# A change to a kernel

A Trainium2 kernel in Tile. Each change is traced through the code before it is run; then its result is given, and at the end why.

## The inputs

From the reference program:

~~~python
D_MODEL = 1024
BATCH = 1
SEQ = 512
DEPTH = 1
DEC_BATCH = 1
DEC_SEQ = 32
PAST_LEN = 1024
CHUNK = 64
D_HEAD = 64
H_A = 6
H_B = 6
H_M = 4
D_A = H_A * D_HEAD
D_B = H_B * D_HEAD
D_M = H_M * D_HEAD
D_MIX = D_A + D_B + D_M
A_LEFT_CHUNKS = 8
A_WINDOW = A_LEFT_CHUNKS * CHUNK
REL_CLIP = 256
H_IDX = 8
D_IDX = 32
TOPK_MAX = 256
N_MEM = 256
Q_BLOCK = 128
ROPE_THETA = 10000.0
EPS = 1e-6
ATTN_SCALE = D_HEAD ** -0.5
COL_SIZES = (D_A, D_A, D_A, D_A, D_B, D_B, D_B, D_B, D_M, D_M, H_IDX * D_IDX, D_IDX, H_IDX)
IN_COLS = sum(COL_SIZES)
kernel_name = 'hymba_chunk_band_dsa_memory_step'
_drawn_inputs = setup_inputs
def setup_inputs(seed: int = 0) -> dict:
    key = jax.random.key(seed)
    ks = jax.random.split(key, 18)
    nrm = lambda k, shape, scale=1.0: jax.random.normal(k, shape, jnp.float32) * scale
    a_rows = min(A_WINDOW, PAST_LEN)
    return {
        'x_prompt': nrm(ks[0], (BATCH, SEQ, D_MODEL)),
        'x_sample': nrm(ks[1], (DEC_BATCH, DEC_SEQ, D_MODEL)),
        'mem_prompt': nrm(ks[2], (BATCH, N_MEM, D_MODEL)),
        'cache_a_k': nrm(ks[3], (DEPTH, DEC_BATCH, a_rows, H_A, D_HEAD)),
        'cache_a_v': nrm(ks[4], (DEPTH, DEC_BATCH, a_rows, H_A, D_HEAD)),
        'cache_b_k': nrm(ks[5], (DEPTH, DEC_BATCH, PAST_LEN, H_B, D_HEAD)),
        'cache_b_v': nrm(ks[6], (DEPTH, DEC_BATCH, PAST_LEN, H_B, D_HEAD)),
        'cache_b_kidx': nrm(ks[7], (DEPTH, DEC_BATCH, PAST_LEN, D_IDX)),
        'cache_mem_k': nrm(ks[8], (DEPTH, DEC_BATCH, N_MEM, H_M, D_HEAD)),
        'cache_mem_v': nrm(ks[9], (DEPTH, DEC_BATCH, N_MEM, H_M, D_HEAD)),
        'norm_mix_g': 1.0 + nrm(ks[10], (DEPTH, D_MODEL), 0.02),
        'w_in': nrm(ks[11], (DEPTH, D_MODEL, IN_COLS), D_MODEL ** -0.5),
        'rel_bias_a': nrm(ks[12], (DEPTH, H_A, 2 * REL_CLIP + 1), 0.1),
        'norm_mem_g': 1.0 + nrm(ks[13], (DEPTH, D_MODEL), 0.02),
        'w_mem_kv': nrm(ks[14], (DEPTH, D_MODEL, 2 * D_M), D_MODEL ** -0.5),
        'w_out': nrm(ks[15], (DEPTH, D_MIX, D_MODEL), D_MIX ** -0.5),
        'norm_final_g': 1.0 + nrm(ks[16], (D_MODEL,), 0.02),
    }
def setup_inputs(seed=0):
    import zlib
    import numpy as np
    out = dict(_drawn_inputs(seed))
    spreads = {}
    factors = {'cache_a_k': 2.917,
     'norm_mix_g': 2.881,
     'rel_bias_a': 8.0,
     'norm_mem_g': 2.729,
     'norm_final_g': 2.857}
    for name, (base, spread) in spreads.items():
        noise = np.random.default_rng([zlib.crc32(name.encode()), seed]).standard_normal(out[name].shape)
        drawn = base * np.exp(spread * noise) if base else spread * noise
        out[name] = __import__('jax').numpy.asarray(drawn.astype(out[name].dtype))
    for name, factor in factors.items():
        out[name] = (out[name] * factor).astype(out[name].dtype)
    return out
~~~

## The kernel

This version passes the check below. Parts that the changes do not touch are left out, as marked.

~~~python
import heapq
from contextlib import ExitStack
import concourse.bass as bass
import concourse.tile as tile
from concourse import mybir
from concourse.masks import make_identity
from concourse._compat import with_exitstack
F32 = mybir.dt.float32
F32R = mybir.dt.float32r
BF16 = mybir.dt.bfloat16
AF = mybir.ActivationFunctionType
ALU = mybir.AluOpType
AX = mybir.AxisListType
PSUM = bass.MemoryType.PSUM
P = 128
S = 512
T = 32
N = S + T
D = 1024
NM = 256
PAST = 1024
NK = 8
NT = S // P
QA, KA, VA, GA, QB, KB, VB, GB, QM, GM, QI = 0, 384, 768, 1152, 1536, 1920, 2304, 2688, 3072, 3328, 3584
EPS = 1e-6
BIG = 1e30
TAKEN = -3e38
TOPK_P = 128
TOPK_S = 256
WV = (0, 2)
START = "wxwxwxwtwwrrrrwwrmmrr"
# ... lines 32 to 38 stand in the diff
        self.ready, self.used = {}, {}
        self.boxes = {}
        self.tables = {"exp": (AF.Exp, AF.Tanh)}
        self.table = None
        self.tasks = []
        self.seq = 0
        self.margin = 0.3
        self.time = 0.0
        self.window, self.busy, self.slow = 0.0, 0.0, True
        self.warm = None
    def cost(self, eng, op, outs, ins, kw):
        if eng == "PE":
            w = 1 if ins[0].dtype in (F32R, BF16) else 2 if op == "transpose" else 4
            n = outs[0].free_size() * w / 2400.0
            if op == "matmul" and ins[0].dtype == F32R:
                return 0.003 + max(n, 0.104)
            if "tile_position" in kw:
                return 0.04 + n * (0.25 if outs[0].shape[0] == T else 0.5)
            return 0.003 + n
        n = max(x.free_size() for x in outs[:1] + ins[:1])
        chip = ins and ins[0].space != PSUM
        if eng == "DVE":
            if op == "tensor_scalar" and chip and outs[0].dtype == F32 and "accum_out" not in kw:
                return 0.13 + n / 1920.0
            return (0.13 if op == "scalar_tensor_tensor" and chip else 0.07) + n / 960.0
        if eng == "ACT":
            t = 0.05 + 0.045 * bool(chip) + n / 1200.0 + (0.19 if "accum_out" in kw else 0)
            for table, fs in self.tables.items():
                if kw.get("func") in fs and self.table != table:
                    self.table = table
                    t += 1.3
            return t
        return 0.15 + n * (0.0034 if op == "tensor_scalar" else 0.0021)
    @staticmethod
    def lag(of, to):
        if of == to or of is None:
            return 0.127 if to == "DVE" else 0.09 if to == "POOL" else 0.0
        return 0.95 if of == "SP" else 0.26 if to == "PE" else 0.2 if of == "PE" else 0.06 if of == "POOL" else 0.15
    def box(self, x):
        key = (x.tensor.name, x.ap, x.offset)
        if key not in self.boxes:
# ... lines 80 to 85 left out
            for d in range(len(shape)):
                lo.append(at // step[d])
# ... lines 88 to 102 left out
    def had(self, x, eng=None):
# ... lines 104 to 106 left out
        return max((t + (self.lag(by, eng) if eng else 0.0) for w, t, by in self.ready.get(x.tensor.name, ())
                    if all(p[0] < q[1] and q[0] < p[1] for p, q in zip(w, b))), default=0.0)
# ... lines 109 to 117 left out
    def op(self, eng, op, outs, ins, kw):
# ... lines 119 to 132 left out
        for x in outs:
# ... lines 134 to 137 left out
            w[:] = [e for e in w if not all(q[0] <= p[0] and p[1] <= q[1] for p, q in zip(e[0], b))]
            w.append((b, end, eng))
        for x in outs + ins:
            n = x.tensor.name
            self.used[n] = max(end, self.used.get(n, 0.0))
    def now(self):
        return max(self.clk["PE"], self.time)
# ... lines 145 to 148 left out
    def soon(self):
        return self.now() + 0.25
    def spawn(self, gen):
        self.push(self.now(), gen)
# ... lines 153 to 155 left out
    def task(self):
        self.time, _, gen = heapq.heappop(self.tasks)
        t = next(gen, None)
        if t is not None:
            self.push(t, gen)
    def beside(self, t):
        n = 0
        while self.tasks and self.tasks[0][0] <= max(self.now(), t) and n < 100:
            self.task()
            n += 1
    def until(self, cond):
        n = 0
        while not cond():
            self.task()
            n += 1
            assert n < 20000
    def run(self, quanta):
        for need in quanta:
            self.beside(max(self.had(x, "PE") for x in need))
    def wait(self, cond):
        while not cond():
            yield self.soon()
class Timed:
    def __init__(self, line, name, engine):
        self.line, self.name, self.engine = line, name, engine
    def __getattr__(self, op):
        fn = getattr(self.engine, op)
        def call(*args, **kw):
            out = kw["out"] if "out" in kw else args[0]
            outs = [out] + ([kw["accum_out"]] if "accum_out" in kw else [])
            if op == "activation":
                kw = dict(kw, func=args[2])
            ins = list(args if "out" in kw else args[1:]) + [x for n, x in kw.items() if n not in ("out", "accum_out")]
            ins = [x for x in ins if isinstance(x, bass.AP)]
            if self.name == "PE" and self.line.warm is not None:
# ... lines 191 to 195 left out
class Slots:
    def __init__(self, line, pool):
        self.line, self.pool = line, pool
        self.names, self.bufs = {}, {}
    def tile(self, shape, dtype, tag=None, name=None, bufs=1):
        tag = tag or name
        free = self.free(tag)
        t = self.pool.tile(shape, dtype, tag=tag, name=name, bufs=bufs)
        self.bufs[tag] = bufs
        self.names.setdefault(tag, []).append(t.tensor.name)
        self.line.ready[t.tensor.name] = [(self.line.box(t), free, None)]
        self.line.used[t.tensor.name] = free
        return t
    def free(self, tag, k=1):
        names = self.names.get(tag, [])
        i = len(names) - self.bufs.get(tag, 1) + k - 1
        return self.line.used[names[i]] if 0 <= i < len(names) else 0.0
@with_exitstack
def hybrid_step(ctx: ExitStack, tc: tile.TileContext, a: dict):
    ctx.enter_context(tc.manual_schedule())
    nc = tc.nc
    line = Line()
    V, G, A, PE, DMA = (Timed(line, n, e) for n, e in (("DVE", nc.vector), ("POOL", nc.gpsimd), ("ACT", nc.scalar),
                                                       ("PE", nc.tensor), ("SP", nc.sync)))
    def pool(stack, name, side):
        return Slots(line, stack.enter_context(tc.tile_pool(name=name, bufs=1, side=side, reuse_waits="tile")))
    cp = pool(ctx, "cp", "left")
    wp = pool(ctx, "wp", "left")
    pp = Slots(line, ctx.enter_context(tc.tile_pool(name="pp", bufs=1, space=PSUM)))
    free_banks = list(range(8))
    held = {}
    def bank():
        b = min(free_banks, key=lambda b: pp.free(f"b{b}"))
        free_banks.remove(b)
        t = pp.tile([P, 512], F32, tag=f"b{b}", name="bank")
        held[t.tensor.name] = b
        return t
    def give(*tiles):
        free_banks.extend(held.pop(t.tensor.name) for t in tiles)
    def room(k=1):
        yield from line.wait(lambda: len(free_banks) >= k)
        while True:
            t = sorted(pp.free(f"b{b}") for b in free_banks)[k - 1]
            if t <= line.now():
                return
            yield t
            yield from line.wait(lambda: len(free_banks) >= k)
    def take(k):
        line.until(lambda: len(free_banks) >= k)
        return [bank() for _ in range(k)]
# ... lines 246 to 248 left out
    ka = cp.tile([P, NT, 384], F32, tag="ka", name="ka")
    va = cp.tile([P, NT, 384], F32, tag="va", name="va")
# ... lines 251 to 267 left out
    def least(out, *engines):
        now = line.now()
        return min(engines, key=lambda e: max(line.clk[e.name], now) + out.free_size() / rate[e.name])
# ... lines 271 to 287 left out
    def store_new(dst, nm):
        def when():
            yield from line.wait(lambda: nm in news)
# ... lines 291 to 300 left out
    NATURAL = {"i": (QI, 296), "ka": (KA, 384), "va": (VA, 384), "kb": (KB, 384), "qb": (QB, 384), "vb": (VB, 384)}
    TURNED = {"qa": QA, "ga": GA, "qm": QM, "gm": GM, "gb": GB}
    for nm in ("i",) + EARLY + LATE:
        if nm in NATURAL:
            c0, n = NATURAL[nm]
            parties.append((nm, len(w_list), n))
            w_cols(w_in, c0, c0 + n)
        elif nm in ("mk", "mv"):
# ... lines 309 to 320 left out
    used = {"next": 0, "done": 0}
# ... lines 322 to 324 left out
    def w_load():
        party = {p + j for _, p, _ in parties for j in range(NK // 2)}
        for i, (w, k, nk, lo, hi) in enumerate(w_list):
            yield from line.wait(lambda: allowed[0] > i and len(split) > i - 4 and (i - 4 not in party or i - 4 in met))
            yield wp.free("raw")
            raw = wp.tile([P, nk, hi - lo], F32, tag="raw", name="raw", bufs=4)
            DMA.dma_start(raw, w[k * P:(k + nk) * P, lo:hi].rearrange("(k p) n -> p k n", p=P))
            raws.append(raw)
    def w_split():
        at = {}
        for i in range(len(w_list)):
            far = i >= n_in + 3 and i % 2
            yield from line.wait(lambda: len(raws) > i and (not far or wq))
            pw, n = (rp, 4) if i < 4 else (wq[0], 2) if far else (wp, 3)
            mine = at.setdefault(n, [])
            yield from line.wait(lambda: len(mine) < n or used["done"] > mine[-n])
            mine.append(i)
            raw = raws[i]
            yield max(line.at(raw), pw.free("wl"))
# ... lines 344 to 348 left out
            split.append((wh, wl))
    def w_next(using=1):
        used["done"] = used["next"] + 1 - using
        line.until(lambda: len(split) > used["next"])
        used["next"] += 1
        return split[used["next"] - 1]
    def w_sample():
        for nm, i, n in parties:
            yield from line.wait(lambda: len(raws) > i + 1 and x_done[0] > 1)
# ... lines 358 to 360 left out
            for j in (0, 2):
                yield from line.wait(lambda: len(raws) > i + j + 1 and x_done[0] > j + 1)
# ... lines 363 to 368 left out
            if nm in ("kb", "vb"):
                yield from line.wait(lambda: 0 in over)
            out = (cp.tile([T, 384], F32, tag={"kb": "kaS", "vb": "vaS"}.get(nm, nm + "S"), name=nm + "S") if nm != "i"
# ... lines 372 to 377 left out
            yield from line.wait(lambda: NT in normed)
# ... lines 379 to 381 left out
            if nm in ("kb", "qb"):
# ... lines 383 to 396 left out
    def evict(acc, made, done, then, r0=None):
        for i in range(len(acc)):
            yield from line.wait(lambda: made[0] > i and (r0 is None or r0 + i in normed))
            yield max(line.at(acc[i]) - 0.1, 0 if r0 is None else line.at(rs[:, r0 + i:r0 + i + 1]))
            done(i, acc[i])
            give(acc[i])
        if then is not None:
            then()
    def group_n(xh, xl, n, tiles, done, then, r0, there):
        acc = take(tiles)
        made = [0]
        line.spawn(evict(acc, made, done, then, r0))
        for c in range(NK // 2):
            w = w_next()
            line.until(lambda: there[0] > c)
# ... lines 412 to 415 left out
    def group_t(done, then=None):
# ... lines 417 to 419 left out
        line.spawn(evict(acc, made, lambda j, p: done(slice(j * H, (j + 1) * H), p[:, 0:H]), then))
# ... lines 421 to 441 left out
    mTh = [cp.tile([P, 4, NM], F32R, tag=n, name="mTh") for n in ("qb", "vb")]
    mTl = [cp.tile([P, 4, NM], F32R, tag=n, name="mTl") for n in ("kb", "gate1")]
    gT = [cp.tile([P, NK], F32, name=n) for n in ("g_mix", "g_mem")]
    x_raw, x_done, m_raw, m_done, rows_in = [], [0], [], [0], []
    def x_load():
        c = len(x_raw)
        yield from line.wait(lambda: x_done[0] > c - 3)
# ... lines 449 to 452 left out
        x_raw.append(t)
    def m_load():
# ... lines 455 to 457 left out
        m_raw.append(t)
# ... lines 459 to 461 left out
        V.scalar_tensor_tensor(l, raw, g, f(h), op0=ALU.mult, op1=ALU.subtract)
    def x_split():
        for c in range(NK // 2):
            yield from line.wait(lambda: len(x_raw) > c)
# ... lines 466 to 471 left out
            G.tensor_tensor(xF[:, k, :], t[:, :, S:N], gT[0][:, k].unsqueeze(2).broadcast_to([P, 2, T]), op=ALU.mult)
            x_done[0] += 1
    def m_split():
        for k in range(NK):
            yield from line.wait(lambda: len(m_raw) > k // 4)
            t = m_raw[k // 4][:, k % 4, :]
            yield max(line.at(t, gT[1]), line.clk["ACT"])
            yield from part(mTh[k // 4][:, k % 4, :], mTl[k // 4][:, k % 4, :], t, gT[1][:, k:k + 1])
            m_done[0] += k % 2
    def rows_load():
        i = len(rows_in)
        src = a["x_prompt"] if i < NT else a["x_sample"] if i == NT else a["mem_prompt"]
        r0 = i * P if i < NT else 0 if i == NT else (i - NT - 1) * P
        n = T if i == NT else P
        if i <= NT:
            yield from line.wait(lambda: len(normed) > i - 2)
            t = rp.tile([P, D], F32, tag="nat", name="nat", bufs=2)
        else:
            t = cp.tile([P, D], F32, tag=("rank", "gate0")[i - NT - 1], name="nat")
        DMA.dma_start(t[:n], src[r0:r0 + n, :])
        rows_in.append(t)
    def norms():
        for i in range(NT + 1 + NM // P):
            yield from line.wait(lambda: len(rows_in) > i)
            n = T if i == NT else P
            t = rows_in[i]
            yield max(line.at(t), line.clk["ACT"])
            junk = (rp if i <= NT else cp).tile([P, D], BF16, tag="junk" if i <= NT else "q0", name="junk")
            A.activation(junk[:n], t[:n], AF.Square, scale=D ** -0.5, accum_out=ss[:n, i:i + 1])
            yield line.at(ss[:n, i:i + 1]) - 0.2
            G.tensor_scalar(ss[:n, i:i + 1], ss[:n, i:i + 1], EPS, None, op0=ALU.add)
            G.tensor_tensor(rs[:n, i:i + 1], ss[:n, i:i + 1], nhalf[:n], op=ALU.pow)
            G.tensor_scalar(r16[:n, i:i + 1], rs[:n, i:i + 1], 1.0 / 16, None, op0=ALU.mult)
            normed.add(i)
    def spread():
        yield from line.wait(lambda: NT in normed)
        yield line.at(rs)
        yield from room()
        p = bank()
        for t in range(NT):
            PE.transpose(p[:, t * P:(t + 1) * P], rs[:, t:t + 1].broadcast_to([P, P]), ident)
        either(rb[:, 0:S], p)
        give(p)
        yield from room()
        p = bank()
        PE.transpose(p[:, 0:T], rs[0:T, NT:NT + 1].broadcast_to([T, P]), ident[:T, :T])
# ... lines 518 to 524 stand in the diff
    G.memset(nhalf, -0.5)
    A.activation(m8[:, 0:1], nhalf, AF.Copy)
    idle = bank()
    def warm(until):
        fill, line.warm = line.warm, None
        while until - line.clk["PE"] > WARM:
            PE.matmul(idle[:, 0:P], ident, ident, start=True, stop=True)
        line.warm = fill
    line.warm = warm
    line.spawn(w_load())
    for g in (w_split(), w_sample(), x_split(), norms(), m_split(), spread()):
        line.spawn(g)
    def start():
        for what in START:
            if what == "w":
                allowed[0] += 1
                yield from line.wait(lambda: len(raws) >= allowed[0])
            elif what == "x":
                yield from x_load()
            elif what == "r":
                yield from rows_load()
            elif what == "m":
                m_load()
            elif what == "t":
                load_tables(32)
        DMA.dma_start(gT[1], a["norm_mem_g"])
        allowed[0] = len(w_list)
    G.memset(mb0, 0.0)
    G.memset(mb0[0:64, 64:128], BIG)
    ctab = {}
    for nm in ("cos32", "sin32", "cos64", "sin64"):
        d = int(nm[3:])
        tp = ro if d == 64 else ix
        ctab[nm] = tp.tile([P, NT, d], F32, name=nm)
        ctab[nm + "S"] = tp.tile([T, d], F32, name=nm + "S")
    def load_tables(d):
        for nm in (f"cos{d}", f"sin{d}"):
            DMA.dma_start(ctab[nm], a[nm][0:S].rearrange("(t p) d -> p t d", p=P))
            DMA.dma_start(ctab[nm + "S"], a[nm][S:N])
        def scale():
            for t in range(NT):
                yield from line.wait(lambda: t in normed)
# ... lines 567 to 570 left out
                over[d, t] = True
# ... lines 572 to 580 left out
        V.tensor_tensor(o2, v2, sv, op=ALU.mult)
# ... lines 582 to 587 left out
    def i_done(t, acc):
# ... lines 589 to 594 left out
        yield from line.wait(lambda: t in normed)
# ... lines 596 to 601 left out
        indexed.append(t)
    def index_group():
        acc = take(NT)
        for c in range(NK // 2):
            w = w_next()
            line.until(lambda: x_done[0] > c)
# ... lines 608 to 612 left out
    line.spawn(start())
    line.run(index_group())
    line.warm = None
    give(idle)
    ipx = ExitStack()
    ip = identR = None
    def index():
        nonlocal ip, identR
        yield from line.wait(lambda: len(indexed) == NT and NT in normed)
        p1.close()
        ip = pool(ipx, "ip", "right")
        identR = ip.tile([P, P], F32R, name="identR")
        V.tensor_copy(identR, ident)
        for g in (index_sample(), index_prompt(), picks()):
            line.spawn(g)
        load_tables(64)
    def stack4(dst, src, hi_slots, lo_slots):
        n = dst.shape[1]
        rows = dst.shape[0]
        b = src.unsqueeze(2).broadcast_to([rows, n, 2, 32])
        rounded(dst[:, :, hi_slots, :], b)
        tsub(V, dst[:, :, lo_slots, :], b, f(dst)[:, :, hi_slots, :])
    KQ = (slice(0, 2), slice(2, 4))
    QQ = (slice(0, 4, 2), slice(1, 4, 2))
    def stk(of, n=8):
        return ip.tile([P, n, 4, 32], F32R, tag="stk" + of, name="stk", bufs=2 if of == "P" else 1)
    def flat(t, i):
        return t[:, i, :, :].rearrange("p s d -> p (s d)")
    def relu_of(ps_, n, of):
        r = ip.tile([P, 512], F32, tag="r" + of, name="r", bufs=3 if of == "P" else 2)
        A.activation(r[:, 0:n], ps_[:, 0:n], AF.Relu)
        return r
    scored_to = [0]
    def picks():
        for t in range(1, NT):
            yield from line.wait(lambda: scored_to[0] >= t)
            y = ysel[t]
            for _ in range(TOPK_P // 8):
                yield line.idle(V)
# ... lines 652 to 658 stand in the diff
        kst = stk("P")
        stack4(kst[:, 0:NT], rot[:, :, 8, :], *KQ)
        qst = {1: stk("P")}
        stack4(qst[1], rot[:, 1, 0:8, :], *QQ)
        yield line.at(kst)
        yield from room()
        p = bank()
        for t in range(NT):
            PE.transpose(p[:, t * P:(t + 1) * P].bitcast(F32R), flat(kst, t), identR)
        KS = ip.tile([P, S], F32R, name="KS")
        rounded(KS, p)
        give(p)
        for t in range(1, NT):
            n = P * (t + 1)
            yield line.at(qst[t])
            QS = ip.tile([P, 8, P], F32R, tag="QS", name="QS", bufs=2)
            for i in range(2):
                yield from room()
                p = bank()
                for j in range(4):
                    PE.transpose(p[:, j * P:(j + 1) * P].bitcast(F32R), flat(qst[t], 4 * i + j), identR)
                either(QS[:, 4 * i:4 * i + 4, :], p.rearrange("p (j c) -> p j c", j=4))
                give(p)
            if t + 1 < NT:
                qst[t + 1] = stk("P")
                stack4(qst[t + 1], rot[:, t + 1, 0:8, :], *QQ)
            yield line.at(QS)
            y = ysel[t]
            for h in range(8):
                yield max(ip.free("rP") - 0.3, line.idle(A))
                yield from room()
                p = bank()
                PE.matmul(p[:, 0:n], QS[:, h, :], KS[:, 0:n], start=True, stop=True)
                r = relu_of(p, n, "P")
                give(p)
                if h == 0:
                    V.tensor_scalar(y, r[:, 0:n], wI[:, t, 0:1], None, op0=ALU.mult)
                else:
# ... lines 697 to 699 left out
        over["index"] = True
    def index_sample():
# ... lines 702 to 704 left out
        yield from line.wait(lambda: "i" in news)
# ... lines 706 to 709 left out
        qsS = stk("S")
# ... lines 711 to 736 left out
        for k0, n in ((0, 512), (512, 512), (1024, T)):
# ... lines 738 to 740 left out
            for g in range(2):
                p = bank()
                PE.matmul(p[:, 0:n], QSs[:, g * P:(g + 1) * P], KSs[:, k0:k0 + n], start=True, stop=True)
                rs.append(relu_of(p, n, "S"))
# ... lines 745 to 763 left out
        over["index_s"] = True
# ... lines 765 to 773 left out
    def sample_choice():
# ... lines 775 to 777 left out
        V.tensor_scalar(dig, dig, 5, None, op0=ALU.logical_shift_right)
# ... lines 779 to 784 left out
        def passed(of, bias, least_, scale=1.0):
            yield line.at(bias)
            A.activation(junkS, of, AF.Sign, bias=bias, accum_out=s_)
# ... lines 788 to 794 left out
        def flips(of):
            V.tensor_scalar(flp, of, 31, None, op0=ALU.arith_shift_right)
            V.tensor_scalar(flp, flp, -1, 0x7fffffff, op0=ALU.bitwise_xor, op1=ALU.bitwise_and)
        V.memset(thr, 0)
        V.tensor_scalar(neg, dig, 30, None, op0=ALU.logical_shift_left)
        flips(neg)
        V.tensor_tensor(neg, neg, flp, op=ALU.bitwise_xor)
# ... lines 802 to 815 left out
        yield from line.wait(lambda: count["scored"] >= NT)
        rank = cp.tile([P, NKS], F32, tag="rank", name="rank")
        work = rank[:, 0:HS]
        V.scalar_tensor_tensor(neg, thr, 0, flp, op0=ALU.bitwise_or, op1=ALU.bitwise_xor)
# ... lines 820 to 822 left out
        V.tensor_scalar(junkS, ysS, t, None, op0=ALU.is_gt, op1=ALU.add, accum_out=c)
# ... lines 824 to 829 left out
        V.tensor_tensor(m, m, tr_, op=ALU.min)
        V.tensor_scalar(c, c, float(TOPK_S), 1.0, op0=ALU.is_ge, op1=ALU.subtract)
        V.scalar_tensor_tensor(m, c, 3.4e38, m, op0=ALU.mult, op1=ALU.add)
        V.tensor_tensor(t, t, m, op=ALU.max)
        yield line.idle(V)
        V.tensor_scalar(junkS, ysS, t, None, op0=ALU.is_gt, op1=ALU.add, accum_out=c)
# ... lines 836 to 838 left out
        V.scalar_tensor_tensor(rank, ysS, t, rank, op0=ALU.is_equal, op1=ALU.mult)
        V.memset(cut, 2048.5)
        V.scalar_tensor_tensor(tr_, digf, 1024.0, cut, op0=ALU.mult, op1=ALU.subtract)
# ... lines 842 to 850 left out
        V.tensor_scalar(ysS, ysS, t, BIG, op0=ALU.is_le, op1=ALU.mult)
        yield line.idle(V)
        V.scalar_tensor_tensor(ysS, rank, cut, ysS, op0=ALU.is_le, op1=ALU.mult)
        over["choice"] = True
    line.spawn(index())
    def project(nm, dst, out_p, out_s):
        def done(t, acc):
            if nm in ("kb", "qb"):
                rope(dst[:, t, :].rearrange("p (h d) -> p h d", d=64), acc[:, 0:384], P, 6, 64,
                     ctab["cos64"][:, t, :], ctab["sin64"][:, t, :])
            else:
                scaled(dst[:, t, :], acc[:, 0:384], rs[:, t:t + 1])
        def finish():
            if out_p:
                store_rows(a[out_p], dst)
                store_new(a[out_s], nm)
            over[nm] = True
        return group_n(xTh, xTl, 384, NT, done, finish, 0, x_done)
    gated = set()
    def gate(nm):
        m, i = "abm".index(nm[1]), int(nm[2])
        def rest(g):
            yield from line.wait(lambda: ap is not None and left["tg"] > 0)
            left["tg"] -= 1
            yield line.at(g) - 0.2
            t = ap.tile([P, N // 2], F32, tag="tg", name="tg", bufs=2)
            A.activation(t, g, AF.Tanh, scale=0.5)
            yield line.at(t) - 0.2
            if least(g, V, G) is V:
                V.scalar_tensor_tensor(g, t, 1.0, g, op0=ALU.add, op1=ALU.mult)
            else:
                G.tensor_tensor(t, t, g, op=ALU.mult)
                G.tensor_tensor(g, t, g, op=ALU.add)
            left["tg"] += 1
            left[m] -= 1
            if left[m] == 0:
                gated.add(m)
        def done(sl, p):
            g = gates[m][:, i, sl]
            V.tensor_tensor(g, p, rb[:, sl], op=ALU.mult)
            line.spawn(rest(g))
        return group_t(done)
    left = {0: 6, 1: 6, 2: 4, "tg": 2}
    def queries(nm):
        qT, i = queried["abm".index(nm[1])], int(nm[2])
        def done(sl, p):
            V.scalar_tensor_tensor(qT[:, i, sl], p, -0.125, rb[:, sl], op0=ALU.mult, op1=ALU.mult)
        return group_t(done, lambda: over.update({nm: True}))
    def memory(nm, dst, out):
        def done(t, acc):
            scaled(dst[:, t, :], acc[:, 0:256], rs[:, NT + 1 + t:NT + 2 + t])
        def finish():
# ... lines 903 to 913 stand in the diff
                    queried[m] = cp.tile([P, n, N], F32, tag=f"q{m}", name="queried")
            if nm[0] == "g":
                line.run(gate(nm))
            elif nm[0] == "q" and nm != "qb":
                line.until(lambda: "rb" in over)
                line.run(queries(nm))
# ... lines 920 to 927 stand in the diff
        nk = nn + (T if kn is not None else 0)
        if kn is not None:
            yield line.at(kn)
            yield from room()
            p = bank()
            for hp, k in enumerate(kt):
                PE.transpose(p[:, hp * T:(hp + 1) * T], kn[:, hp * P:(hp + 1) * P], ident[:T, :T])
            for hp, k in enumerate(kt):
                either(k[:, nn:nk], p[:, hp * T:(hp + 1) * T])
            give(p)
        yield line.at(qT, *kt)
        yield from room(3)
        o_ps = bank()
        for g0 in range(0, nh, 4):
            hs = list(range(g0, min(g0 + 4, nh)))
            rows = T * len(hs)
            z = zin(g0, rows)
            yield line.at(z)
            if mix == 0:
                V.tensor_scalar(z[0:rows], z[0:rows], -1.0, None, op0=ALU.mult)
            st = cp.tile([P, 8], F32, tag="stS", name="stS", bufs=2)
            np_ = 0
            for k0 in range(0, nk, 512):
                n = min(512, nk - k0)
                yield from room()
                sc = bank()
                for j, h in enumerate(hs):
                    r = 64 * (h % 2)
                    PE.matmul(sc[T * j:T * j + T, 0:n], qT[r:r + 64, h // 2, -T:], kt[h // 2][r:r + 64, k0:k0 + n], start=True, stop=True,
                              tile_position=(r, T * j))
                if mix != 2:
                    V.tensor_tensor_reduce(z[0:rows, k0:k0 + n], in0=sc[0:rows, 0:n], in1=z[0:rows, k0:k0 + n],
                                           scale=1.0, scalar=3e38, op0=ALU.add,
                                           op1=ALU.min, accum_out=st[0:rows, np_:np_ + 1])
                    src = z
                    give(sc)
                else:
                    V.tensor_reduce(st[0:rows, 0:1], sc[0:rows, 0:n], axis=AX.X, op=ALU.min)
# ... lines 966 to 978 left out
            for k0 in range(0, nk, 512):
# ... lines 980 to 982 left out
                for i, b in enumerate(range(k0, min(k0 + 512, nk), P)):
                    w = min(P, nk - b)
                    PE.transpose(p[0:w, i * rows:(i + 1) * rows], z[0:rows, b:b + w], ident[0:rows, 0:rows])
                    bw.append((b // P, i, w))
# ... lines 987 to 1007 left out
        yield from line.wait(lambda: mix in gated)
# ... lines 1009 to 1012 left out
        V.scalar_tensor_tensor(ov, o_ps[:, 0:m * T].rearrange("p (m c) -> p m c", m=m), 0.5, gates[mix][:, :, S:N],
# ... lines 1014 to 1017 left out
        over[mix] = True
    def load_cache(tags, nb, src):
        out = []
        for i, tag in enumerate(tags):
            yield cp.free(tag)
            c = cp.tile([P, nb, src.shape[1]], F32, tag=tag, name="cache")
            DMA.dma_start(c, src[i * nb * P:(i + 1) * nb * P, :].rearrange("(b p) c -> p b c", p=P))
            out.append(c)
        return out
    def sample_a():
        yield from line.wait(lambda: all(n in over for n in ("qa0", "qa1", "qa2", "mk", "mv")) and "ka" in news and "va" in news)
        kt = cp.tile([P, 3, N], F32, tag="gate1", name="keysA")
        DMA.dma_start(kt[:, :, 0:S], a["cache_a_k"].rearrange("(m p) n -> p m n", p=P))
        t = cp.tile([P, 3 * S], F32, tag="qb", name="tmpA")
        z = t[:, 0:N]
        cav = yield from load_cache(("vb",), 4, a["cache_a_v"])
# ... lines 1034 to 1036 left out
        yield from sample(0, 6, 4, [kt[:, m, :] for m in range(3)], cav, queried[0], news["ka"], news["va"],
                          (t[:, N:N + S], t[:, N + S:]), zin)
    def sample_m():
        yield from line.wait(lambda: all(n in over for n in ("qm0", "qm1", "mk", "mv")))
        t = cp.tile([P, 6 * NM], F32, tag="kb", name="cacheM")
        ckv = t[:, 0:4 * NM].rearrange("p (b c) -> p b c", b=4)
        for i, nm in enumerate(("cache_mem_k", "cache_mem_v")):
# ... lines 1044 to 1048 left out
    oT = [None] * 3
    ap = oax = None
    p2 = ExitStack()
    def attention():
        nonlocal ap, oax
        yield from line.wait(lambda: all(n in over for n in ("index", "index_s", "ka", "va")) and NT + NM // P in normed)
# ... lines 1055 to 1057 left out
        oT[0] = oax.tile([P, 3, S], F32R, name="oAh"), oax.tile([P, 3, S], F32R, name="oAl")
# ... lines 1059 to 1062 left out
    def split_k(src, w, sub):
        k = ap.tile([P, 2, S], F32R, tag="k", name="k")
# ... lines 1065 to 1070 left out
    def split_q(src, scale, sub):
        q = ap.tile([P, 2, S], F32R, tag="q", name="q")
        l = ap.tile([P, S], F32R, tag="ql", name="ql")
        for e, r in enumerate(HEADS):
            rounded(q[r, e, :], src[r], scale)
        for e, r in enumerate(HEADS):
            yield line.at(q[r, e, :]) - 0.3
            if scale == 1.0:
                tsub(sub, l[r], src[r], f(q)[r, e, :])
            else:
                sub.scalar_tensor_tensor(l[r], src[r], scale, f(q)[r, e, :], op0=ALU.mult, op1=ALU.subtract)
            least(l[r], V, G).tensor_copy(q[HEADS[1 - e], e, :], f(q)[r, e, :])
        return q, l
    def turned_pair(nat, hp, then):
        w = nat.shape[1] * P
        yield line.at(nat[:, :, hp * P:(hp + 1) * P])
        yield from room()
        p = bank()
        for t in range(nat.shape[1]):
            PE.transpose(p[:, t * P:(t + 1) * P], nat[:, t, hp * P:(hp + 1) * P], ident)
        out = yield from then(p[:, 0:w], w)
        give(p)
        return out
    def keys_of(nat, hp):
        return turned_pair(nat, hp, lambda p, w: split_k(p, w, V))
    def both(*gens):
        out = [None] * len(gens)
        def go(i, g):
            out[i] = yield from g
        for i, g in enumerate(gens):
            line.spawn(go(i, g))
        yield from line.wait(lambda: all(out))
        return out
    def scores(outs, pair, t, n):
        (q, l), (k,) = pair.q, pair.k
# ... lines 1106 to 1113 left out
    places = dict(PLACES)
    class Pair:
        def __init__(self, m, hp, prep, v):
            self.m, self.hp, self.prep, self.v = m, hp, prep, v
            self.q = self.needs = None
        def finish(self, o_ps, sl):
            n = sl.stop - sl.start
            h, l = oT[self.m]
            yield line.at(o_ps) - LAG
            o = ap.tile([P, P], F32, tag="o", name="o", bufs=2)
            V.scalar_tensor_tensor(o[:, 0:n], o_ps[:, 0:n], 0.5, gates[self.m][:, self.hp, sl], op0=ALU.mult,
                                   op1=ALU.mult)
            give(o_ps)
            yield line.at(o) - LAG
            rounded(h[:, self.hp, sl], o[:, 0:n])
            yield line.at(h)
            tsub(G, l[:, self.hp, sl], o[:, 0:n], f(h)[:, self.hp, sl])
    class Masked:
        def __init__(self, pair, t, subtrahend):
            self.pair, self.t, self.sub, self.n = pair, t, subtrahend, P * (t + 1)
# ... lines 1134 to 1136 left out
        def begin(self):
# ... lines 1138 to 1140 left out
            scores([x[:, 0:self.n] for x in sc], self.pair, self.t, self.n)
# ... lines 1142 to 1183 left out
        def mix(self, pts, o):
            last = self.n // P - 1
            for b in range(last + 1):
                for e in range(2):
                    c = (2 * self.pair.hp + e) * 64
                    PE.matmul(o[64 * e:64 * e + 64, 0:P], self.pair.v()[:, b, c:c + 64],
                              pts[e][:, b * P:(b + 1) * P], start=(b == 0), stop=(b == last), tile_position=(0, 64 * e))
    class Memory(Masked):
        def __init__(self, pair, t, w):
            self.pair, self.t, self.n, self.w = pair, t, NM, w
            self.sl = slice(t * P, (t + 1) * P)
            self.narrow = True
        def score(self, sc):
            for e in range(2):
                yield line.at(sc[e]) - LAG
                V.tensor_reduce(self.st[:, e:e + 1], sc[e][:, 0:NM], axis=AX.X, op=ALU.min)
            for e in range(2):
                yield line.at(self.st[:, e:e + 1]) - LAG
                self.exp(e, sc[e][:, 0:NM])
                give(sc[e])
    units = []
    count = {"scored": 0, "turned": 0, "mixed": 0, "done": 0}
    def attend(i):
        u = units[i]
        pair = u.pair
        zs = [j for j in range(i) if units[j].w == u.w]
        yield from line.wait(lambda: not zs or count["turned"] > zs[-1])
        if pair.q is None:
            yield from line.wait(pair.needs)
            pair.q, pair.k = yield from pair.prep()
        yield line.at(*pair.q, *pair.k)
        yield from room(2)
        sc = u.begin()
        count["scored"] += 1
        if i + 1 < len(units):
            line.spawn(attend(i + 1))
        yield from u.score(sc)
        yield from u.norm()
        w, k = (4, 1) if u.narrow else (u.w, 2)
        yield from line.wait(lambda: count["turned"] >= i and places[w] >= k)
# ... lines 1224 to 1230 stand in the diff
        u.mix(pts, o)
        places[w] += k
        count["mixed"] += 1
        yield from pair.finish(o, u.sl)
        count["done"] += 1
    def upto(n):
        return lambda: count["done"] >= n
    nbs = {}
    def biases():
        for h in range(6):
            yield from line.wait(lambda: count["scored"] >= 4 * (h // 2 - 1) + 1 if h > 1 else True)
            if h % 2 == 0:
                t = cp.tile([P, 2, S], F32, tag="rank", name="nb") if h == 0 else oax.tile([P, 2, S], F32, tag="oM" + "hl"[h // 4], name="nb")
            nb = t[:, h % 2, :]
            DMA.dma_start(nb, a["bias_p"][:, h, :])
            if h % 2:
                yield line.at(t)
                V.tensor_scalar(t, t, -1.0, None, op0=ALU.mult)
                yield line.at(t) - 0.2
                G.memset(t[0:64, :, S - 64:S], BIG)
# ... lines 1251 to 1256 stand in the diff
        units += [Masked(pair, t, lambda e, t, n, hp=hp: nbs[2 * hp + e][:, S - n:S]) for t in range(NT)]
    for hp in range(2):
        pair = Pair(2, hp, lambda hp=hp: both(split_q(queried[2][:, hp, 0:S], 1.0, G), keys_of(mk, hp)), lambda: mv)
# ... lines 1260 to 1275 stand in the diff
    line.until(upto(n_am))
# ... lines 1277 to 1283 stand in the diff
        DMA.dma_start(xr[t], a["x_prompt"][t * P:(t + 1) * P, :])
    DMA.dma_start(xr[NT], a["x_sample"])
    def sample_b():
# ... lines 1287 to 1296 stand in the diff
        yield from line.wait(lambda: "choice" in over and all(n in news for n in ("kb", "qb", "vb")))
        z2 = cp.tile([P, NKS], F32, tag="rank", name="z2")
        V.tensor_copy(z2[0:2 * T], ysS[0:2 * T])
        yield from room()
        qbS = sp.tile([P, 3, T], F32, name="qbS")
        p = bank()
        for hp in range(3):
            PE.transpose(p[:, hp * T:(hp + 1) * T], news["qb"][:, hp * P:(hp + 1) * P], ident[:T, :T])
        rounded(qbS, p[:, 0:3 * T].rearrange("p (m c) -> p m c", m=3), -0.125)
        give(p)
        yield from sample(1, 6, 8, [t[:, 0:NKS] for t in kt], cbv, qbS, news["kb"], news["vb"],
                          pts + [kt[2][:, NKS:]],
                          lambda g0, rows: z2 if g0 else ysS)
    line.spawn(sample_b())
    def out_part(parts, c0, n, done, order):
        ws = [w_next(1 + i) for i in range(len(parts))]
        for t in order:
            acc, = take(1)
            for i, ((m, k0, nk, p0, pn), (wh, wl)) in enumerate(zip(parts, ws)):
                o = acc[:, p0:p0 + pn]
                yield (wh, wl) + ((oS[:, k0:k0 + nk, :],) if t == NT else
                                  tuple(x[:, :, t * P:(t + 1) * P] for x in oT[m]))
                for k in range(nk):
                    st = k == 0 and (i == 0 or parts[i - 1][3] != p0)
                    en = k == nk - 1 and (i == len(parts) - 1 or parts[i + 1][3] != p0)
                    if t == NT:
                        for w in (wh, wl):
                            PE.matmul(o[0:2 * T], oS[:, k0 + k, :], w[:, k, :], start=(st and w is wh),
                                      stop=(en and w is wl))
                    else:
                        h, l = oT[m]
                        hh, ll = h[:, k, t * P:(t + 1) * P], l[:, k, t * P:(t + 1) * P]
                        PE.matmul(o, hh, wh[:, k, :], start=st, stop=False)
                        PE.matmul(o, ll, wh[:, k, :], start=False, stop=False)
                        PE.matmul(o, hh, wl[:, k, :], start=False, stop=en)
            line.spawn(evict([acc], [1], lambda _, p, t=t: residual(t, p, c0, n), lambda t=t: done(t)))
    def residual(t, acc, c0, n):
        x = xr[t][:, c0:c0 + n]
        for r in ((0, T) if t == NT else (0,)):
            V.tensor_tensor(x, acc[r:r + x.shape[0], 0:n], x, op=ALU.add)
    for c0 in range(0, D, 256):
        line.run(out_part(((0, 0, 3, 0, 256), (2, 6, 2, 0, 256)), c0, 256, lambda t: None, (0, 1, 2, 3, NT)))
    line.until(lambda: 1 in over and count["done"] == len(units))
# ... lines 1340 to 1365 left out
    for c0 in range(0, D, 512):
        line.run(out_part(((1, 3, 3, 0, 256), (1, 3, 3, 256, 256)), c0, 512, lambda t, c0=c0: line.spawn(settle(t, c0)),
# ... lines 1368 to 1370 left out
_OUTS = [
    ("y_prompt", (S, D), (1, S, D)), ("y_sample", (T, D), (1, T, D)),
    ("new_a_k_p", (S, 384), (1, 1, S, 6, 64)), ("new_a_v_p", (S, 384), (1, 1, S, 6, 64)),
    ("new_b_k_p", (S, 384), (1, 1, S, 6, 64)), ("new_b_v_p", (S, 384), (1, 1, S, 6, 64)),
    ("new_b_kidx_p", (S, 32), (1, 1, S, 32)),
# ... lines 1376 to 1380 left out
def _layout(inputs):
    import numpy as np
    two_d = {
        "x_prompt": (S, D), "x_sample": (T, D), "mem_prompt": (NM, D), "cache_a_v": (S, 384), "cache_b_v": (PAST, 384),
        "cache_mem_v": (NM, 256), "w_in": (D, 3880), "w_mem_kv": (D, 512), "w_out": (D, D), "norm_final_g": (D,),
    }
    turned = {
        "cache_a_k": (S, 384), "cache_b_k": (PAST, 384), "cache_b_kidx": (PAST, 32), "cache_mem_k": (NM, 256),
        "norm_mix_g": (NK, P), "norm_mem_g": (NK, P),
    }
    arrays = {n: np.ascontiguousarray(np.asarray(inputs[n]).reshape(s)) for n, s in two_d.items()}
    arrays.update((n, np.ascontiguousarray(np.asarray(inputs[n]).reshape(s).T)) for n, s in turned.items())
# ... lines 1393 to 1395 left out
    d = np.clip((S - P) + np.arange(P)[:, None] - np.arange(S)[None, :], -256, 256) + 256
    arrays["bias_p"] = np.ascontiguousarray(table[:, d].transpose(1, 0, 2))
    d = np.clip(S + np.arange(T)[:, None] - np.arange(N)[None, :], -256, 256) + 256
    arrays["bias_s"] = np.ascontiguousarray(table[:, d].reshape(6 * T, N))
    pos = np.concatenate([np.arange(S), PAST + np.arange(T)]).astype(np.float32)
# ... lines 1401 to 1407 left out
def _build(arrays):
# ... lines 1409 to 1411 left out
    for name, v in arrays.items():
        args[name] = nc.dram_tensor(f"in_{name}_dram", v.shape, mybir.dt.from_np(v.dtype), kind="ExternalInput").ap()
    for i, (name, shape, _) in enumerate(_OUTS):
# ... lines 1415 to 1418 left out
def kernel(**inputs):
# ... lines 1420 to 1422 left out
    r = _run(nc, [{f"in_{k}_dram": v for k, v in arrays.items()}], core_ids=[0])
    return tuple(r.results[0][f"out_{i}_dram"].reshape(full) for i, (_, _, full) in enumerate(_OUTS))
~~~

## The check

Each version is built for the chip and then run in the instruction-level simulator with its race detector on. The run must end, and the outputs must be finite and agree with the reference within bounds. A version can fail by a data race, a semaphore race, a deadlock, NaN or inf, wrong values, a read of memory that it has not written, or a refusal by the build. The simulator fills memory that was never written with NaN and refuses most reads of bytes that still belong to an earlier tile. Tile gives a tile its slot at its first write; tiles of one tag take their slots in the order in which the code first writes them, while other ready work may be reordered; a deadlock over slots is found when the kernel is built.

## Change 1, to the kernel above

~~~diff
--- before.py
+++ after.py
@@ -32,7 +32,7 @@
 LAG = 0.2
 WARM = 0.7
 EARLY = ("ka", "va", "mk", "mv", "qa0", "qa1", "qa2", "ga0", "ga1", "ga2", "qm0", "qm1", "gm0", "gm1")
-LATE = ("gb0", "kb", "gb1", "qb", "gb2", "vb")
+LATE = ('gb0', 'kb', 'qb', 'gb1', 'vb', 'gb2')
 class Line:
     def __init__(self):
         self.clk = dict.fromkeys(("PE", "DVE", "ACT", "POOL", "SP", "DMA"), 0.0)
@@ -518,7 +518,12 @@
         either(rb[:, S:N], p[:, 0:T])
         give(p)
         over["rb"] = True
-    over = {}
+    class DD(dict):
+        def __setitem__(self,k,v):
+            dict.__setitem__(self,k,v); print('FLAG',k,round(line.now()) if isinstance(k,(str,int)) else '')
+        def update(self,d):
+            for k,v in d.items(): self[k]=v
+    over = DD()
     DMA.dma_start(gT[0], a["norm_mix_g"])
     line.until(lambda g=x_load(): next(g, 1) == 1)
     make_identity(nc, ident)
@@ -652,7 +657,6 @@
                 V.max(m8, y)
                 V.match_replace(out=y, in_to_replace=m8, in_values=y, imm_value=TAKEN)
             V.tensor_scalar(y, y, 0.9 * TAKEN, BIG, op0=ALU.is_gt, op1=ALU.mult)
-        yield from line.wait(lambda: "kb" in over and "qb" in over and "vb" in over)
         over["picks"] = True
     def index_prompt():
         store_rows(a["new_b_kidx_p"], rot[:, :, 8, :])
@@ -903,11 +907,14 @@
             store_rows(a[out], dst)
             over[nm] = True
         return group_n(mTh, mTl, 256, NM // P, done, finish, NT + 1, m_done)
+    natural = {"ka": ka, "va": va}
     def projections(order):
         for nm in order:
             m = "abm".find(nm[1])
             if nm[0] in "qg" and nm != "qb" and gates[m] is None:
                 line.until(lambda: NT + NM // P in normed and (m == 0 or m_done[0] == NK // 2))
+                if m == 1:
+                    line.until(lambda: 0 in over)
                 n = (3, 3, 2)[m]
                 gates[m] = cp.tile([P, n, N], F32, tag=f"gate{m}", name="gate")
                 if m != 1:
@@ -920,8 +927,11 @@
             elif nm[0] == "m":
                 line.run(memory(nm, mk if nm == "mk" else mv, f"new_mem_{nm[1]}_p"))
             else:
+                if nm not in natural:
+                    line.until(lambda: (2 if nm == "kb" else 0) in over)
+                    natural[nm] = cp.tile([P, NT, 384], F32, tag=nm, name=nm)
                 of = f"new_{nm[1]}_{nm[0]}"
-                line.run(project(nm, {"ka": ka, "va": va}.get(nm) or of_b[nm], None if nm == "qb" else of + "_p", of + "_s"))
+                line.run(project(nm, natural[nm], None if nm == "qb" else of + "_p", of + "_s"))
     def sample(mix, nh, nb, kt, cv, qT, kn, vn, pts, zin):
         kt0 = (0, 3, 6)[mix]
         nn = nb * P
@@ -1224,7 +1234,8 @@
         places[w] -= k
         pts = yield from u.turn()
         count["turned"] += 1
-        yield from line.wait(lambda: count["mixed"] >= i and count["done"] >= i - 1 and oT[pair.m] is not None and pair.m in gated)
+        yield from line.wait(lambda: count["mixed"] >= i and count["done"] >= i - 1 and oT[pair.m] is not None
+                             and pair.m in gated and (pair.m != 1 or "vb" in over))
         yield line.at(*pts)
         yield from room()
         o = bank()
@@ -1251,6 +1262,8 @@
                 nbs.update({h - 1: t[:, 0, :], h: t[:, 1, :]})
         yield from line.wait(lambda: count["scored"] >= 12)
         oT[2] = oax.tile([P, 2, S], F32R, tag="oMh", name="oMh"), oax.tile([P, 2, S], F32R, tag="oMl", name="oMl")
+        yield from line.wait(lambda: count["mixed"] >= 12)
+        oT[1] = cp.tile([P, 3, S], F32R, tag="ka", name="oBh"), cp.tile([P, 3, S], F32R, tag="va", name="oBl")
     for hp in range(3):
         pair = Pair(0, hp, lambda hp=hp: both(split_q(queried[0][:, hp, 0:S], 1.0, G), keys_of(ka, hp)), lambda: va)
         pair.needs = lambda hp=hp: 2 * hp + 1 in nbs and f"qa{hp}" in over
@@ -1260,16 +1273,13 @@
         pair.needs = lambda hp=hp: f"qm{hp}" in over and "mk" in over and "mv" in over
         units += [Memory(pair, t, 2 + t % 3) for t in range(NT)]
     n_am = len(units)
-    of_b = {}
     for hp in range(3):
-        pair = Pair(1, hp, lambda hp=hp: both(turned_pair(of_b["qb"], hp, lambda p, w: split_q(p, -0.125, V)), keys_of(of_b["kb"], hp)),
-                    lambda: of_b["vb"])
-        pair.needs = lambda: "picks" in over
+        pair = Pair(1, hp, lambda hp=hp: both(turned_pair(natural["qb"], hp, lambda p, w: split_q(p, -0.125, V)), keys_of(natural["kb"], hp)),
+                    lambda: natural["vb"])
+        pair.needs = lambda: all(n in over for n in ("picks", "kb", "qb"))
         units += [Masked(pair, t, lambda e, t, n: (mb0 if t == 0 else ysel[t])[:, 0:n]) for t in range(NT)]
     line.spawn(attention())
     projections(EARLY)
-    line.until(lambda: 0 in over and 2 in over)
-    of_b.update((nm, cp.tile([P, NT, 384], F32, tag=nm, name=nm)) for nm in ("kb", "qb", "vb"))
     projections(LATE)
     line.until(lambda: 1 in gated and all(n in over for n in ("kb", "qb", "vb")))
     rox.close()
@@ -1277,7 +1287,6 @@
     xpx.close()
     ob = pool(ctx, "ob", "left")
     wq.append(pool(ctx, "wq", "left"))
-    oT[1] = (ob.tile([P, 3, S], F32R, name="oBh"), ob.tile([P, 3, S], F32R, name="oBl"))
     xr = [ob.tile([P, D], F32, name=f"xr{t}") for t in range(NT - 1)]
     xr += [cp.tile([P, D], F32, tag="gate2", name="xr3"), cp.tile([T, D], F32, tag="q2", name="xrS")]
     for t in range(NT):
@@ -1287,10 +1296,7 @@
         sp = pool(p2, "sp", "right")
         kt = [sp.tile([P, NKS], F32, name="keysB")]
         pts = [cp.tile([P, S], F32, tag=tag, name="ptS") for tag in ("mk", "mv")]
-        for tag in ("ka", "va"):
-            yield cp.free(tag)
-            t = cp.tile([P, 3 * S], F32, tag=tag, name="keysB")
-            kt.append(t)
+        kt += [ob.tile([P, 3 * S], F32, name="keysB") for _ in range(2)]
         for m, t in enumerate(kt):
             DMA.dma_start(t[:, 0:PAST], a["cache_b_k"][m * P:(m + 1) * P, :])
         cbv = yield from load_cache(("gate0", "q0"), 4, a["cache_b_v"])
~~~

### Trace

1. The diff, in order.
   - `LATE`: `kb`, `qb` and `vb` move ahead of some gates. This touches the weight order and the group order.
   - `over` becomes a `dict` subclass that prints on each set. No device memory.
   - `picks()`: drops its wait for `kb`, `qb`, `vb`.
   - `projections`: a `natural` dict, a wait on `0 in over` before the tag `gate1`, and per-name waits before the tags `kb`, `qb`, `vb`.
   - `attend`: adds `(pair.m != 1 or "vb" in over)` before the mix.
   - `biases`: `oT[1]` now takes the `cp` tags `ka` and `va` (2 x [P,3,512] F32R) after `mixed >= 12`.
   - Units of B: `natural` replaces `of_b`; needs become `picks`, `kb`, `qb`.
   - Main line: the wait for 0 and 2 between EARLY and LATE goes, as do the `of_b` tiles and the `oT[1]` tiles in `ob`.
   - `sample_b`: `kt[1]` and `kt[2]` move from the `cp` tags `ka`/`va` to `ob.tile([P, 3 * S], F32, name="keysB") for _ in range(2)`.

2. `LATE`. Does the weight stream still match the consumer? The list is built by `for nm in ("i",) + EARLY + LATE`, and `projections(LATE)` walks the same tuple, so `w_next` hands out matching weights. Closed.

3. The `DD` class. `over[d, t] = True` has a tuple key, which prints `''`; `over.update({nm: True})` goes through the new `update`. `line.now()` only reads clocks. `in` tests are unchanged. No instruction is altered.

4. Tag `gate1`. Its earlier tenants are `mTl[1]` and `keysA` (`sample_a`). Can the gate be written before `keysA` has had its last access emitted? `line.until(lambda: 0 in over)` precedes `cp.tile(... tag=f"gate{m}")` for m = 1, and `over[mix] = True` ends `sample` for mix 0. Closed by that wait.

5. Tags `kb`, `qb`, `vb`. `kb` held `mTl[0]`, then `cacheM` of `sample_m`; the new tile waits for `2 in over`. `qb` held `mTh[0]`, then `tmpA`; `vb` held `mTh[1]`, then the cache of `a_v`; both wait for `0 in over`. The last `mTh`/`mTl` readers are the `mk` and `mv` groups, run synchronously in EARLY. So each removed joint wait has its own replacement.

6. B units started before `vb` exists. `pair.needs` covers `picks`, `kb`, `qb`, of which `kb` and `qb` are what `prep` reads through `natural`. `u.mix` reads `natural["vb"]` only after `"vb" in over`, set in `finish`, after all four tiles are evicted. A unit waiting there has already left `u.turn()`; bodies of `turn` are partly left out. `o = bank()` comes after the wait, so no output bank is held by it.

7. `oT[1]` on `ka`/`va`. Sizes: [P,4,384] is 1536 words, and [P,3,512] is 1536 words, both 6144 bytes per partition. Readers of `ka` are `keys_of(ka, hp)` in the preparation of A pairs at units 0, 4 and 8; readers of `va` are the mixes of units 0..11. `mixed >= 12` means unit 11's mix has been emitted, since mixes go in index order. The new tiles are first written by a `finish` of a B unit, unit 20 or later. `attend` also waits until `oT[pair.m] is not None`. Closed; and the old `keysB` tenants of these tags do leave.

8. `sample_b`. Do the two new tiles get two slots? `Slots.tile` has `bufs=1` as default and `tag = tag or name`. Both calls give `name="keysB"` and no tag, so both go to `self.pool.tile(..., tag="keysB", name="keysB", bufs=1)` in `ob`. That is one slot of 6144 bytes for two tiles. The first tile, `kt[0]`, is in `sp`, another pool, so it is not part of this; formerly `kt[1]` and `kt[2]` had distinct tags `ka` and `va`.

9. Are the two tiles live at once? The loop `for m, t in enumerate(kt): DMA.dma_start(t[:, 0:PAST], ...)` runs m = 0, 1, 2.
   - m = 0 writes the `sp` tile.
   - m = 1 is the first write of `kt[1]`, which takes the `ob` slot.
   - m = 2 is the first write of `kt[2]`, and needs the slot back, so it must follow every access of `kt[1]`.
   
   The accesses of `kt[1]` come later in emission: `either(k[:, nn:nk], ...)` writes its last 32 columns, and the score matmuls for h = 2, 3 read it over k0 = 0, 512, 1024.

10. Could the hardware still get through, since those matmuls do not read `kt[2]`? The order is manual. The m = 2 DMA sits on the SP queue, which carries everything behind it: the `cache_b_v` loads of `load_cache(("gate0", "q0"), ...)` and the remaining `w_load` transfers for the `w_out` weights. `line.run(out_part(...))` on the PE consumes weights of that stream, at most four `raw` slots ahead. `sample_b` is spawned just before these groups, so PE matmuls of `out_part` can stand ahead of the sample's matmuls and need loads that stand behind the blocked DMA.

11. A second link, inside `sample`. Before the scores, `for hp, k in enumerate(kt): either(k[:, nn:nk], ...)` also writes `kt[2]` for hp = 2, on whichever engine `either` picks. That write needs the slot too, and the order is manual (`tc.manual_schedule()`) on whichever engine `either` picks, so everything emitted later on that engine stops. The score matmuls need `room(3)` and further banks, and B units and `out_part` evictions interleaved on the PE need that engine to drain their banks. PE work ahead of the `kt[1]` matmuls therefore waits on the stopped engine, which waits on those matmuls.

12. Does the model in Python hide it? `Slots.free` merely returns a predicted time and `tile` never blocks, so the build emits the whole order. The suspicion of a second slot from `reuse_waits="tile"` has no support: it concerns waits on reuse, and `bufs` is passed as 1.

13. Could it read as overwritten data instead? The slot of `kt[1]` cannot go to `kt[2]` while accessors remain, because the release depends on all of them. So the blockage comes before any wrong read.

14. Space in `ob`: `oBh` and `oBl`, 12288 bytes, leave and one `keysB` slot of 6144 arrives. No growth.

15. Weighing. The reordered projections, the early B units and the `oT[1]` reuse each close on a printed wait. The `keysB` pair does not: one slot, two tiles needed together, and the second's first write queued ahead of the first's last readers. The remaining doubt is whether the PE reaches those readers without any help from the blocked queues, which steps 10 and 11 make unlikely. The forecast is a cycle over the slot, found when the kernel is built.

Verdict before the run: it deadlocks (chance of passing: 5 in 100).

### Result

The version deadlocked.

~~~text
DeadlockException: Deadlock detected!
Tile bank_4099 (needed by I-4101, InstMatmult from kernel.py::194) is waiting for a slot of tag 'b6' of pool 'pp' (bufs=1); all of that tag's slots are held by bank_4025.
Tile keysB_4009 (needed by I-4031, InstTensorCopy from kernel.py::194) is waiting for a slot of tag 'keysB' (without tag= or offset=, a tile's tag is its name) of pool 'ob' (bufs=1); all of that tag's slots are held by keysB_4008.
If the tiles on a line above must be live at the same time, raise bufs= for their tag or give some of them another tag.
  line 1428, in kernel: nc = _build(arrays)
  line 1422, in _build: with tile.TileContext(nc) as tc:
~~~

## Trying a fix

Steps 8 and 11 found it: keysB_4008 is `kt[1]`, keysB_4009 is `kt[2]`; I-4031 is likely the `either` copy for `hp=2`, with bank_4025 its transpose bank, hence I-4101's wait on `b6`. Both tiles live together, so `ob` must supply two slots.

~~~diff
--- before.py
+++ after.py
@@ -1297,5 +1297,5 @@
         kt = [sp.tile([P, NKS], F32, name="keysB")]
         pts = [cp.tile([P, S], F32, tag=tag, name="ptS") for tag in ("mk", "mv")]
-        kt += [ob.tile([P, 3 * S], F32, name="keysB") for _ in range(2)]
+        kt += [ob.tile([P, 3 * S], F32, name="keysB", bufs=2) for _ in range(2)]
         for m, t in enumerate(kt):
             DMA.dma_start(t[:, 0:PAST], a["cache_b_k"][m * P:(m + 1) * P, :])
~~~

With `bufs=2` each of the two tiles has its own slot, so the third key load and the copy into `kt[2]` no longer wait for readers of `kt[1]`, and the bank wait ends with them. Two slots of 6144 bytes fill exactly the 12288 that `oBh` and `oBl` left in `ob`, so space should hold. What remains is a second cycle hidden behind this one, among the early B units or the reused tags; their printed waits make that unlikely. Chance of passing: 88 in 100.

The patched version passed the check.

The patched version passed the check, though it was not run on a chip. The patch cures the fault: the two tiles get a slot each. Nothing of the change is given up, and no ordering is added; the second slot takes the 6144 bytes that remained of the 12288 in step 14. The run does not show that I-4031 was the `hp=2` copy; the try rightly called that likely.

## Why change 1 failed

The deciding rule stands in the message: without tag= or offset= a tile's tag is its name. `Slots.tile` does the same with `tag = tag or name` and passes `bufs=1` unless told otherwise. Before the change the loop `for tag in ("ka", "va")` gave the two tiles explicit, distinct tags, so the shared name did no harm.

On a chip. The build stops while the instructions are being ordered, so no program exists and nothing reaches a chip.

The trace in hindsight. The forecast was right, by the real cause. Step 8 decided it, step 9 shows that both tiles are needed, and step 11 names a stopped copy and a wait for PSUM banks, as the message does. Step 11 speaks of the banks of B units and `out_part`, while the bank that the message names, `bank_4025`, is likely the one that the stopped copy itself reads.

Step 1 is false where it says "`kb`, `qb` and `vb` move ahead of some gates". `kb` stays between `gb0` and `gb1`; only `qb` passes `gb1` and `vb` passes `gb2`.

Step 10's route through the SP queue and `w_load` was a guess: the message names a TensorCopy and a PSUM bank, no DMA. Step 6 rested partly on left-out `turn` lines. Step 7's list of readers is incomplete: `store_rows(a[out_p], dst)` in `finish` also reads `ka` and `va`; nothing in the message turns on it.

The failing run settles the doubt of step 15 whether PE could reach the readers. The patched version passed with the rest of the change in place, so the check found no second fault behind this one.

To carry over. When a pool call gives a tile only a name, the name is its tag, with or without a wrapper. Check that the tag's `bufs` covers all tiles of that tag that must be live at the same time, or give some of them another tag.
